# Vector engine's top-k selection: how its steps are issued across the projection slots

A Trainium2 kernel in raw Bass, reviewed for correctness before it was run.

## The reference

~~~python
import jax, jax.numpy as jnp
from jax import lax
import numpy as np
D_MODEL = 1024
BATCH = 1
SEQ = 256
DEPTH = 1
DEC_BATCH = 8
DEC_SEQ = 4
PAST_LEN = 256
PAGE_SIZE = 128
HEAD_DIM = 64
H_A = 8
HKV_A = 1
G_A = H_A // HKV_A
H_IDX = 8
D_IDX = 64
TOPK_A_MAX = 256
H_B = 8
HKV_B = 2
G_B = H_B // HKV_B
MOBA_BLOCK = 256
TOPK_B = 3
D_FF = 2752
ROPE_THETA = 10000.0
EPS = 1e-6
Q_BLOCK = 128
W_QA = H_A * HEAD_DIM
W_KA = HKV_A * HEAD_DIM
W_VA = HKV_A * HEAD_DIM
W_QI = H_IDX * D_IDX
W_KI = D_IDX
W_WI = H_IDX
W_QB = H_B * HEAD_DIM
W_KB = HKV_B * HEAD_DIM
W_VB = HKV_B * HEAD_DIM
N_IN = W_QA + W_KA + W_VA + W_QI + W_KI + W_WI + W_QB + W_KB + W_VB + 2 * D_MODEL
kernel_name = "hybrid_dsa_moba_macaron_step"
def rms_norm(x, g):
    xf = x.astype(jnp.float32)
    y = xf * lax.rsqrt(jnp.mean(xf * xf, axis=-1, keepdims=True) + EPS)
    return (y * g.astype(jnp.float32)).astype(x.dtype)
def rope(x, pos):
    half = x.shape[-1] // 2
    inv = ROPE_THETA ** (-jnp.arange(half, dtype=jnp.float32) / half)
    ang = pos.astype(jnp.float32)[:, None] * inv[None, :]
    cos = jnp.cos(ang)[:, None, :]
    sin = jnp.sin(ang)[:, None, :]
    xf = x.astype(jnp.float32)
    x1, x2 = xf[..., :half], xf[..., half:]
    return jnp.concatenate([x1 * cos - x2 * sin, x2 * cos + x1 * sin], axis=-1).astype(x.dtype)
def swiglu(x, w_in, w_out):
    hu = x @ w_in
    g, u = hu[..., :D_FF], hu[..., D_FF:]
    return (jax.nn.silu(g) * u) @ w_out
def split_cols(z):
    sizes = (W_QA, W_KA, W_VA, W_QI, W_KI, W_WI, W_QB, W_KB, W_VB, D_MODEL, D_MODEL)
    outs, start = [], 0
    for s in sizes:
        outs.append(z[..., start:start + s])
        start += s
    return outs
def project(h, pos, w_in, q_norm_a, k_norm_a, q_norm_b, k_norm_b, gate_bias):
    b, t, _ = h.shape
    qa, ka, va, qi, ki, wi, qb, kb, vb, ga, gb = split_cols(h @ w_in)
    return {
        "qa": rope(rms_norm(qa.reshape(b, t, H_A, HEAD_DIM), q_norm_a), pos),
        "ka": rope(rms_norm(ka.reshape(b, t, HKV_A, HEAD_DIM), k_norm_a), pos),
        "va": va.reshape(b, t, HKV_A, HEAD_DIM),
        "qi": rope(qi.reshape(b, t, H_IDX, D_IDX), pos),
        "ki": rope(ki.reshape(b, t, 1, D_IDX), pos).reshape(b, t, D_IDX),
        "wi": wi * (H_IDX ** -0.5),
        "qb": rope(rms_norm(qb.reshape(b, t, H_B, HEAD_DIM), q_norm_b), pos),
        "kb": rope(rms_norm(kb.reshape(b, t, HKV_B, HEAD_DIM), k_norm_b), pos),
        "vb": vb.reshape(b, t, HKV_B, HEAD_DIM),
        "ga": ga + gate_bias[:D_MODEL],
        "gb": gb + gate_bias[D_MODEL:],
    }
def dsa_attend(qa, qi, wi, pos, ka, va, ki, k_sel):
    n_q = qa.shape[0]
    n_keys = ka.shape[0]
    s = jnp.einsum('qhd,sd->qhs', qi.astype(jnp.float32), ki.astype(jnp.float32)) * (D_IDX ** -0.5)
    score = jnp.einsum('qh,qhs->qs', wi.astype(jnp.float32), jax.nn.relu(s))
    key_pos = jnp.arange(n_keys)
    score = jnp.where(key_pos[None, :] <= pos[:, None], score, -jnp.inf)
    _, sel = lax.top_k(score, k_sel)
    valid = sel <= pos[:, None]
    ks = ka[sel]
    vs = va[sel]
    qg = qa.reshape(n_q, HKV_A, G_A, HEAD_DIM)
    logits = jnp.einsum('qngd,qknd->qngk', qg, ks).astype(jnp.float32) * (HEAD_DIM ** -0.5)
    logits = jnp.where(valid[:, None, None, :], logits, -jnp.inf)
    p = jax.nn.softmax(logits, axis=-1).astype(vs.dtype)
    return jnp.einsum('qngk,qknd->qngd', p, vs).reshape(n_q, H_A * HEAD_DIM)
def moba_attend(qb, pos, kb_blocks, vb_blocks, kb_mean):
    n_q = qb.shape[0]
    n_blk = kb_blocks.shape[0]
    qg = qb.reshape(n_q, HKV_B, G_B, HEAD_DIM)
    own = pos // MOBA_BLOCK
    gate = jnp.einsum('qngd,jnd->qngj', qg.astype(jnp.float32), kb_mean)
    past = jnp.arange(n_blk)[None, :] < own[:, None]
    gate = jnp.where(past[:, None, None, :], gate, -jnp.inf)
    n_top = min(TOPK_B, n_blk)
    _, sel = lax.top_k(gate, n_top)
    sel_ok = sel < own[:, None, None, None]
    own_b = jnp.broadcast_to(own[:, None, None, None], sel.shape[:-1] + (1,))
    blocks = jnp.concatenate([sel, own_b.astype(sel.dtype)], axis=-1)
    blk_ok = jnp.concatenate([sel_ok, jnp.ones(own_b.shape, dtype=bool)], axis=-1)
    kvh = jnp.arange(HKV_B)[None, :, None, None]
    ks = kb_blocks.transpose(2, 0, 1, 3)[kvh, blocks]
    vs = vb_blocks.transpose(2, 0, 1, 3)[kvh, blocks]
    key_pos = blocks[..., None] * MOBA_BLOCK + jnp.arange(MOBA_BLOCK)
    mask = blk_ok[..., None] & (key_pos <= pos[:, None, None, None, None])
    logits = jnp.einsum('qngd,qngjkd->qngjk', qg, ks).astype(jnp.float32) * (HEAD_DIM ** -0.5)
    logits = jnp.where(mask, logits, -jnp.inf)
    shp = logits.shape
    p = jax.nn.softmax(logits.reshape(shp[:3] + (-1,)), axis=-1).reshape(shp).astype(vs.dtype)
    return jnp.einsum('qngjk,qngjkd->qngd', p, vs).reshape(n_q, H_B * HEAD_DIM)
def seq_attend(qa, qi, wi, qb, pos, ka, va, ki, kb, vb, k_sel):
    n_keys = ka.shape[0]
    n_blk = -(-n_keys // MOBA_BLOCK)
    pad = n_blk * MOBA_BLOCK - n_keys
    kb_blocks = jnp.pad(kb, ((0, pad), (0, 0), (0, 0))).reshape(n_blk, MOBA_BLOCK, HKV_B, HEAD_DIM)
    vb_blocks = jnp.pad(vb, ((0, pad), (0, 0), (0, 0))).reshape(n_blk, MOBA_BLOCK, HKV_B, HEAD_DIM)
    kb_mean = jnp.mean(kb_blocks.astype(jnp.float32), axis=1)
    n_q = qa.shape[0]
    qblk = Q_BLOCK if n_q % Q_BLOCK == 0 else n_q
    nqb = n_q // qblk
    def blk(a):
        return a.reshape((nqb, qblk) + a.shape[1:])
    def step(args):
        qa_, qi_, wi_, qb_, pos_ = args
        return (dsa_attend(qa_, qi_, wi_, pos_, ka, va, ki, k_sel),
                moba_attend(qb_, pos_, kb_blocks, vb_blocks, kb_mean))
    oa, ob = lax.map(step, (blk(qa), blk(qi), blk(wi), blk(qb), blk(pos)))
    return oa.reshape(n_q, H_A * HEAD_DIM), ob.reshape(n_q, H_B * HEAD_DIM)
def mix_group(t, ka, va, ki, kb, vb, pos, k_sel):
    def per_seq(args):
        qa, qi, wi, qb, ka_, va_, ki_, kb_, vb_ = args
        return seq_attend(qa, qi, wi, qb, pos, ka_, va_, ki_, kb_, vb_, k_sel)
    return lax.map(per_seq, (t["qa"], t["qi"], t["wi"], t["qb"], ka, va, ki, kb, vb))
def merge(t, oa, ob, w_up_a, w_up_b, w_out):
    m = jax.nn.sigmoid(t["ga"]) * (oa @ w_up_a) + jax.nn.sigmoid(t["gb"]) * (ob @ w_up_b)
    return m @ w_out
def gather_pages(pool, page_table):
    g = pool[page_table]
    return g.reshape((page_table.shape[0], -1) + pool.shape[2:])
def setup_inputs(seed: int = 0) -> dict:
    key = jax.random.key(seed)
    ks = jax.random.split(key, 32)
    n_pages = PAST_LEN // PAGE_SIZE
    n_used = DEC_BATCH * n_pages
    n_pool = n_used + n_used // 4
    def nrm(k, shape, scale=1.0):
        return jax.random.normal(k, shape, jnp.float32) * scale
    def gain(k, shape):
        return 1.0 + 0.01 * jax.random.normal(k, shape, jnp.float32)
    page_table = jax.random.permutation(ks[7], n_pool)[:n_used].reshape(DEC_BATCH, n_pages).astype(jnp.int32)
    return {
        "x_prompt": nrm(ks[0], (BATCH, SEQ, D_MODEL)),
        "x_sample": nrm(ks[1], (DEC_BATCH, DEC_SEQ, D_MODEL)),
        "cache_k_a": nrm(ks[2], (DEPTH, n_pool, PAGE_SIZE, HKV_A, HEAD_DIM)),
        "cache_v_a": nrm(ks[3], (DEPTH, n_pool, PAGE_SIZE, HKV_A, HEAD_DIM)),
        "cache_kidx_a": nrm(ks[4], (DEPTH, n_pool, PAGE_SIZE, D_IDX)),
        "cache_k_b": nrm(ks[5], (DEPTH, n_pool, PAGE_SIZE, HKV_B, HEAD_DIM)),
        "cache_v_b": nrm(ks[6], (DEPTH, n_pool, PAGE_SIZE, HKV_B, HEAD_DIM)),
        "page_table": page_table,
        "ffn1_norm": gain(ks[8], (DEPTH, D_MODEL)),
        "ffn1_w_in": nrm(ks[9], (DEPTH, D_MODEL, 2 * D_FF), D_MODEL ** -0.5),
        "ffn1_w_out": nrm(ks[10], (DEPTH, D_FF, D_MODEL), D_FF ** -0.5),
        "mix_norm": gain(ks[11], (DEPTH, D_MODEL)),
        "w_in": nrm(ks[12], (DEPTH, D_MODEL, N_IN), D_MODEL ** -0.5),
        "q_norm_a": gain(ks[13], (DEPTH, HEAD_DIM)),
        "k_norm_a": gain(ks[14], (DEPTH, HEAD_DIM)),
        "q_norm_b": gain(ks[15], (DEPTH, HEAD_DIM)),
        "k_norm_b": gain(ks[16], (DEPTH, HEAD_DIM)),
        "gate_bias": nrm(ks[17], (DEPTH, 2 * D_MODEL), 0.01),
        "w_up_a": nrm(ks[18], (DEPTH, H_A * HEAD_DIM, D_MODEL), (H_A * HEAD_DIM) ** -0.5),
        "w_up_b": nrm(ks[19], (DEPTH, H_B * HEAD_DIM, D_MODEL), (H_B * HEAD_DIM) ** -0.5),
        "w_out": nrm(ks[20], (DEPTH, D_MODEL, D_MODEL), D_MODEL ** -0.5),
        "ffn2_norm": gain(ks[21], (DEPTH, D_MODEL)),
        "ffn2_w_in": nrm(ks[22], (DEPTH, D_MODEL, 2 * D_FF), D_MODEL ** -0.5),
        "ffn2_w_out": nrm(ks[23], (DEPTH, D_FF, D_MODEL), D_FF ** -0.5),
    }
def reference(x_prompt, x_sample, cache_k_a, cache_v_a, cache_kidx_a, cache_k_b, cache_v_b, page_table,
              ffn1_norm, ffn1_w_in, ffn1_w_out, mix_norm, w_in, q_norm_a, k_norm_a, q_norm_b, k_norm_b,
              gate_bias, w_up_a, w_up_b, w_out, ffn2_norm, ffn2_w_in, ffn2_w_out):
    seq = x_prompt.shape[1]
    n_new = x_sample.shape[1]
    past_len = page_table.shape[1] * cache_k_a.shape[2]
    pos_p = jnp.arange(seq, dtype=jnp.int32)
    pos_s = past_len + jnp.arange(n_new, dtype=jnp.int32)
    k_sel_p = min(TOPK_A_MAX, seq // 4)
    k_sel_s = min(TOPK_A_MAX, (past_len + n_new) // 4)
    names = ("ka", "va", "ki", "kb", "vb")
    rows_p = {n: [] for n in names}
    rows_s = {n: [] for n in names}
    xp, xs = x_prompt, x_sample
    for l in range(DEPTH):
        xp = xp + 0.5 * swiglu(rms_norm(xp, ffn1_norm[l]), ffn1_w_in[l], ffn1_w_out[l])
        xs = xs + 0.5 * swiglu(rms_norm(xs, ffn1_norm[l]), ffn1_w_in[l], ffn1_w_out[l])
        tp = project(rms_norm(xp, mix_norm[l]), pos_p, w_in[l], q_norm_a[l], k_norm_a[l],
                     q_norm_b[l], k_norm_b[l], gate_bias[l])
        ts = project(rms_norm(xs, mix_norm[l]), pos_s, w_in[l], q_norm_a[l], k_norm_a[l],
                     q_norm_b[l], k_norm_b[l], gate_bias[l])
        oa, ob = mix_group(tp, tp["ka"], tp["va"], tp["ki"], tp["kb"], tp["vb"], pos_p, k_sel_p)
        xp = xp + merge(tp, oa, ob, w_up_a[l], w_up_b[l], w_out[l])
        def with_past(pool, new):
            return jnp.concatenate([gather_pages(pool[l], page_table).astype(new.dtype), new], axis=1)
        oa, ob = mix_group(ts, with_past(cache_k_a, ts["ka"]), with_past(cache_v_a, ts["va"]),
                           with_past(cache_kidx_a, ts["ki"]), with_past(cache_k_b, ts["kb"]),
                           with_past(cache_v_b, ts["vb"]), pos_s, k_sel_s)
        xs = xs + merge(ts, oa, ob, w_up_a[l], w_up_b[l], w_out[l])
        xp = xp + 0.5 * swiglu(rms_norm(xp, ffn2_norm[l]), ffn2_w_in[l], ffn2_w_out[l])
        xs = xs + 0.5 * swiglu(rms_norm(xs, ffn2_norm[l]), ffn2_w_in[l], ffn2_w_out[l])
        for n in names:
            rows_p[n].append(tp[n])
            rows_s[n].append(ts[n])
    return (xp, xs,
            jnp.stack(rows_p["ka"]), jnp.stack(rows_p["va"]), jnp.stack(rows_p["ki"]),
            jnp.stack(rows_p["kb"]), jnp.stack(rows_p["vb"]),
            jnp.stack(rows_s["ka"]), jnp.stack(rows_s["va"]), jnp.stack(rows_s["ki"]),
            jnp.stack(rows_s["kb"]), jnp.stack(rows_s["vb"]))
_drawn_inputs = setup_inputs
def setup_inputs(seed=0):
    import zlib
    import numpy as np
    out = dict(_drawn_inputs(seed))
    spreads = {}
    factors = {'ffn1_norm': 7.722,
     'mix_norm': 4.898,
     'q_norm_a': 52.953,
     'k_norm_a': 32.371,
     'q_norm_b': 56.998,
     'k_norm_b': 22.032,
     'gate_bias': 64.0,
     'ffn2_norm': 42.088}
    for name, (base, spread) in spreads.items():
        noise = np.random.default_rng([zlib.crc32(name.encode()), seed]).standard_normal(out[name].shape)
        drawn = base * np.exp(spread * noise) if base else spread * noise
        out[name] = __import__('jax').numpy.asarray(drawn.astype(out[name].dtype))
    for name, factor in factors.items():
        out[name] = (out[name] * factor).astype(out[name].dtype)
    return out
~~~

## The kernel before

This version passed the check below.

Parts that the change does not touch are left out, as marked.

~~~python
from contextlib import ExitStack
import numpy as np
import concourse.bass as bass
from concourse import mybir
F32 = mybir.dt.float32
F32R = mybir.dt.float32r
BF16 = mybir.dt.bfloat16
I32 = mybir.dt.int32
ALU = mybir.AluOpType
ACT = mybir.ActivationFunctionType
AX = mybir.AxisListType.X
P = 128
EPS = 1e-6
ROPE_THETA = 10000.0
NEG = -float(2.0 ** 100)
TAKEN = -3.0e38
TAKEN_LIMIT = -2.0e38
NP_TOK, N_SEQ, N_NEW = 256, 8, 4
NS_TOK = N_SEQ * N_NEW
N = NP_TOK + NS_TOK
PAST = 256
PAGE = 128
NPG = PAST // PAGE
HD = 64
HEADS = 8
TOPK_PROMPT = NP_TOK // 4
TOPK_SAMPLE = (PAST + N_NEW) // 4
NK_S = PAST + NS_TOK
D = 1024
KB = D // P
DFF = 2752
FB = -(-DFF // P)
FTAIL = DFF - (FB - 1) * P
TC = 256
NR, NU = 3, 4
AHEAD = NU
C_ID, C_SWAP, C_BLK, C_ONE = 0, P, 2 * P, 3 * P
C_COS, C_SIN = 4 * P, 4 * P + N
C_CAUSAL = C_SIN + N
C_MASKS = C_CAUSAL + 2 * P
C_EXP = C_MASKS + NK_S
C_EXPT = C_EXP + 2 * P
C_HSEL = C_EXPT + 2 * NS_TOK
C_ALL = C_HSEL + HEADS
def shape_constants():
# ... lines 46 to 48 left out
    pos = np.concatenate([np.arange(NP_TOK), np.tile(PAST + np.arange(N_NEW), N_SEQ)]).astype(np.float32)
    ang = (pos[None, :] * inv[:, None]).astype(np.float32)
    c[:, C_COS:C_COS + N] = np.tile(np.cos(ang), (4, 1))
    c[:, C_SIN:C_SIN + N] = np.tile(np.concatenate([-np.sin(ang), np.sin(ang)]), (2, 1))
# ... lines 53 to 57 left out
    keys = np.arange(2 * P)
    c[:, C_CAUSAL:C_CAUSAL + 2 * P] = np.where(keys[None, :] <= P + p[:, None], 0.0, NEG)
    b, t = np.arange(NS_TOK) // N_NEW, np.arange(NS_TOK) % N_NEW
    c[:NS_TOK, C_MASKS + PAST:C_MASKS + NK_S] = np.where(
        (b[:, None] == b[None, :]) & (t[None, :] <= t[:, None]), 0.0, NEG)
    rb, rh, rt = p // 32, p % 32 // N_NEW, p % N_NEW
    for g in range(2):
# ... lines 65 to 67 left out
    c[:, C_HSEL:C_HSEL + HEADS] = rh[:, None] == np.arange(HEADS)[None, :]
    return c
def weight_plan():
    tiles, units, first = [], [], {}
# ... lines 72 to 115 left out
    qbh = [((s * HD), HD, qb + (m + 4 * s) * HD) for m in range(4) for s in range(2)]
    at = lambda m, a: [(a + qbh[2 * m + s][0], HD, qbh[2 * m + s][2]) for s in range(2)]
    one((0, HD, va), (HD, HEADS, wi), *at(0, P))
    one(*at(1, 0), *at(2, P))
    one(*at(3, 0), (P, P, wqa))
    one((0, TC, wqa + P))
    one((0, P, wqa + 3 * P), (P, P, ga))
    for g in range(7):
        one((0, TC, ga + P + g * TC))
    one((0, P, ga + 15 * P))
    base = first["P"][0]
    for u in range(U_END):
        units.append((base + u // 2, (u % 2) * P, HD + HEADS if u == U_VW else P, KB))
    first["U"] = len(tiles), len(units)
    for c in range(D // TC):
        n = len(tiles)
        tiles.append([(0, P, 0, 4, 0, TC, "w_up_a", 0, c * TC)]
                     + [(s * HD, HD, 4, 4, 0, TC, "w_up_b", s * 4 * HD, c * TC) for s in range(2)])
        units.extend((n, m * P, P, KB) for m in range(2))
    first["O"] = len(tiles), len(units)
    for c in range(D // TC):
        n = len(tiles)
        tiles.append([(0, P, 0, KB, 0, TC, "w_out", 0, c * TC)])
        units.extend((n, m * P, P, KB) for m in range(2))
    ffn(2)
    return tiles, units, first
U_QI, U_KA, U_KI, U_KB, U_VB, U_VW, U_QB, U_QA, U_GATE, U_END = 0, 4, 5, 6, 7, 8, 9, 13, 17, 33
NORMED = [U_KA, U_KB] + list(range(U_QB, U_QA + 4))
LAST_QUERY = {U_KB: 0, U_QB + 3: 1, U_QA + 3: 2}
ROTATED = [u for u in range(U_GATE) if u not in (U_VB, U_VW)]
GAIN_OF = {U_KA: 41, U_KB: 43} | {u: 42 for u in range(U_QB, U_QB + 4)} | {u: 40 for u in range(U_QA, U_QA + 4)}
GAIN_ROWS = 44
IDX, MOBA, DSA = 0, 1, 2
N_STEPS = 24
STEPS_OF_SLOT = {12 + i: [2 * i, 2 * i + 1] for i in range(4)} | {u: [u - 9] for u in range(17, U_END)}
KEY_SLOTS = {u: (2 * u - 2, 2 * u - 1) for u in range(1, 7)}
TOK_SLOT = 11
ROT_DELAY = 3
CHORE_SLOT, CHORES_PER_SLOT = 20, 3
def step_kind(m):
    kind, a = divmod(m, 8)
    return (kind, 1, a) if a < 4 else (kind, 0, a - 4) if a < 6 else (kind, 2, a - 6)
def step_heads(form, i):
    return (i // 2, [2 * (i % 2), 2 * (i % 2) + 1], 2 * P) if form == 1 else (i, [0, 1, 2, 3], P)
def out_group(m):
    kind, form, i = step_kind(m)
    g = (kind - 1) * 3 + {1: 0, 0: 1, 2: 2}[form]
    return g, i == {1: 3, 0: 1, 2: 1}[form]
def build(nc, a, o):
    tiles, units, first = weight_plan()
    landed, total = [], [0] * NR
    for n, t in enumerate(tiles):
        total[n % NR] += 16 * len(t)
        landed.append(total[n % NR])
    tile_split = [0] * len(tiles)
    for v, u in enumerate(units):
        tile_split[u[0]] = v + 1
    ctx = ExitStack()
    with ctx:
        sems = {}
        def sem(name):
            sems[name] = ctx.enter_context(nc.semaphore(name))
            return sems[name]
        here = [-(-nc.sbuf_base // 128) * 128]
        def sb(name, shape, dt=F32, at=None):
            size = int(np.prod(shape[1:])) * (2 if dt == BF16 else 4)
            where = here[0] if at is None else at
            t = nc.alloc_sbuf_tensor_at(name, shape, dt, offset=where)
            if at is None:
                here[0] += -(-size // 32) * 32
            return t, where
        def new(name, shape, dt=F32):
            return sb(name, shape, dt)[0]
        raw = new("raw", [P, NR, KB, TC])
        whi = new("whi", [P, NU, KB, P], F32R)
# ... lines 191 to 195 left out
        hlo = new("hlo", [P, FB, N], F32R)
        blk = lambda i: at_h + i * N * 4
        xtok, _ = sb("xtok", [P, 3, D], at=at_h)
        qi, _ = sb("qi", [P, 4, N], at=blk(0))
# ... lines 200 to 207 left out
        roots, _ = sb("roots", [P, 2, N], at=blk(41))
        masksb, _ = sb("masksb", [NS_TOK, NK_S], BF16, at=blk(43))
        expb, _ = sb("expb", [NS_TOK, 2 * P], BF16, at=blk(43) + 2 * NK_S)
        kt, at_kt = sb("kt", [P, 3, N_SEQ, PAST])
        ytok, _ = sb("ytok", [P, 3, D], at=at_kt)
# ... lines 213 to 236 left out
        qz = new("qz", [P, 3, 2 * P])
        acc1 = new("acc1", [P, 2 * P])
        acc0 = new("acc0", [P, P])
        acc_s = new("acc_s", [NS_TOK, NK_S])
        best = new("best", [P, 8])
        sel1 = new("sel1", [P, 2 * P], BF16)
        sel0 = new("sel0", [P, P], BF16)
        sel_s = new("sel_s", [NS_TOK, NK_S], BF16)
        nmax = new("nmax", [P, 4 * N_STEPS])
        rsum = new("rsum", [P, 4 * N_STEPS])
# ... lines 247 to 250 left out
        wexp = new("wexp", [P, 2, NS_TOK])
        assert here[0] <= nc.sbuf_usable_end and end_kraw <= nc.sbuf_usable_end, (here, end_kraw, nc.sbuf_usable_end)
        ps = [ctx.enter_context(nc.psum_tensor(f"ps{i}", [P, 512], F32)) for i in range(8)]
        zloc = ([qi[:, i, :] for i in range(4)] + [kv[:, i, :] for i in range(5)]
                + [qb[:, i, :] for i in range(4)] + [qa[:, i, :] for i in range(4)])
        KT_OF = {IDX: 0, MOBA: 1, DSA: 2}
        Q_OF = {IDX: qi, MOBA: qb, DSA: qa}
        K_OF = {IDX: kv[:, 1, :], MOBA: kv[:, 2, :], DSA: kv[:, 0, :]}
        c_ = lambda at, n, rows_=P: cst[0:rows_, at:at + n]
        raw_in = [sem(f"raw_in{i}") for i in range(NR)]
        (tail_in, x_in, x_rest_in, const_in, consts_in, rows_in, ptab_in, pages_in, out_done) = [sem(s) for s in
# ... lines 262 to 278 left out
        pv_done, out_hi, out_lo = [sem(s) for s in "pv_done out_hi out_lo".split()]
        idx_acc, score_ps, score_ready, sel_ready = [sem(s) for s in "idx_acc score_ps score_ready sel_ready".split()]
        (up_b_done, sig_ready, a_gated, b_gated, m_scaled, m_hi, m_lo, o_evac) = [sem(s) for s in
            "up_b_done sig_ready a_gated b_gated m_scaled m_hi m_lo o_evac".split()]
        yT_done, y_ready = [sem(s) for s in "yT_done y_ready".split()]
        dve_chain, pool_chain = [sem(s) for s in "dve_chain pool_chain".split()]
        LOOP_TILES, LOOP_UNITS, LOOP_PAIRS = 6, 12, 6
        G_LOOPS = FB // 2 // 3
        G_HEAD = 2
        D_LOOPS = D // TC // 2
        FIRST_SPLITS = {4: (0,), 7: (1,), 8: (2, 3)}
        MS_AFTER = (2, 1)
        MS_BANK = (7, 0, 7)
        BANKS_FREE = 3
        DOWN_FREE = 3
        TAIL_IN = 33
        UP_A_BANK = (0, 1, 4, 5)
        UP_B_BANK = (7, 6, 2, 3)
        KEYS_BANK = (3, 0)
        def landed_per_turn(n):
            return landed[n + LOOP_TILES] - landed[n]
        def keys_of(g):
            return kt[:, g // 4, :, :].rearrange("p b k -> p (b k)")[:, (g % 4) * 512:(g % 4 + 1) * 512]
        def index_among(u, those):
            return those.index(u)
        def sample_columns(ap, kind, s):
            order = "p (b s m t) -> p s m b t" if kind == MOBA else "p (b m s t) -> p s m b t"
            return ap.rearrange(order, b=N_SEQ, m=4, s=2, t=N_NEW)[:, s]
        def z_bank(u):
            return (6, 7, 1, 2)[u] if u < 4 else 6 + u % 2
        def last_of_bank(u):
            return u - 2 if u >= 6 else u - 4
        def out_views(t, bank, kind, form):
            if form < 2:
                return [(t[:, :, form * P:(form + 1) * P], bank[:, :].rearrange("p (m q) -> p m q", m=4))]
            halves = [slice(s * HD, (s + 1) * HD) for s in range(2)]
            return [(t[h, :, NP_TOK:N].rearrange("p m (b t) -> p m b t", t=N_NEW),
                     sample_columns(bank[h, 0:2 * P], kind, s)) for s, h in enumerate(halves)]
        block = ctx.enter_context(nc.Block())
        @block.sync
        def _(sp):
            def load(n, it=None, turns=1):
                if n >= NR:
                    free = max(tile_split[n - NR + LOOP_TILES * i] - LOOP_UNITS * i for i in range(turns))
                    free = free if it is None else free + LOOP_UNITS * it
                    sp.wait_ge(w_hi, free)
# ... lines 325 to 366 left out
        def _(pool):
            pool_ops = [0]
            def squares(r, ready, base):
                n = pool_ops[0]
                for k in range(KB + 1):
                    if k < KB:
# ... lines 373 to 375 left out
                        dst = sq_block[k % 2] if k else ssq
                        nc.gpsimd.tensor_tensor(dst, x[:, k, :], x[:, k, :], ALU.mult).then_inc(pool_chain, 1)
                    if k >= 2:
                        pool.wait_ge(pool_chain, n + 2 * k - 2)
# ... lines 380 to 412 left out
            def weigh(m):
# ... lines 414 to 418 left out
                r = rinv[:, 4 * m:4 * m + nh].unsqueeze(2).to_broadcast([P, nh, w])
                nc.gpsimd.tensor_tensor(pv, pv, r, ALU.mult).then_inc(probs_ready, 1)
            for u in range(U_END):
                if u - 1 != NORMED[-1]:
# ... lines 423 to 425 left out
                if u - ROT_DELAY in ROTATED:
                    i = index_among(u - ROT_DELAY, ROTATED)
                    z = zloc[u - ROT_DELAY]
                    pool.wait_ge(swapped, i + 1)
                    nc.gpsimd.tensor_tensor(z, z, c_(C_COS, N), ALU.mult).then_inc(rot_cos, 1)
                    pool.wait_ge(rot_cos, i + 1)
                    pool.wait_ge(rot_ready, i + 1)
                    nc.gpsimd.tensor_tensor(z, z, rot_tmp[:, i % 2, :], ALU.add).then_inc(z_final, 1)
                    if u - ROT_DELAY in LAST_QUERY:
                        pool.wait_ge(z_final, i + 1)
# ... lines 436 to 439 left out
                if u - 1 in NORMED:
                    i = index_among(u - 1, NORMED)
                    pool.wait_ge(zg_ready, i + 1)
                    pool.wait_ge(zrstd_ready, i + 1)
                    nc.gpsimd.tensor_tensor(zloc[u - 1], zloc[u - 1], roots[:, i % 2, :], ALU.mult).then_inc(zn_ready, 1)
                if u == TOK_SLOT:
                    pool.wait_ge(tok_ready, 3)
# ... lines 447 to 641 left out
        def _(dve):
            chained = [0]
            def link(ins):
                chained[0] += 1
                ins.then_inc(dve_chain, 1)
# ... lines 647 to 659 left out
            for c in (40, 42):
                nc.vector.tensor_scalar(gains[:, c:c + 1], gains[:, c:c + 1], HD ** -0.5, None, ALU.mult).then_inc(scaled_gains, 1)
            def scale(r, k, ready, base, it=0):
                dve.wait_ge(ready, base + k + 1 + 4 * it)
# ... lines 664 to 667 left out
                else:
                    at, g = bass.ds(4 * it + k, 1), bass.ds(4 * it + 8 * r + k, 1)
                    dve.wait_ge(n_lo, KB * r + k - 1 + 4 * it)
                nc.vector.tensor_scalar(tmp[:, k % 2, :, :], x[:, at, :], gains[:, g], None, ALU.mult).then_inc(scaled, 1)
            def norm_lo(r, k, it=0):
                dve.wait_ge(n_hi, KB * r + k + 1 + 4 * it)
# ... lines 674 to 676 left out
            def inverse_rms(r):
                dve.wait_ge(root_ready, r + 1)
                link(nc.vector.reciprocal(rstd[:], rms))
            for k in range(KB + 1):
                if k < KB:
# ... lines 682 to 686 left out
            dve.wait_ge(consts_in, 16)
            nc.vector.tensor_copy(idb[:], c_(C_ID, P)).then_inc(masks_ready, 1)
            nc.vector.tensor_copy(causalb[:], c_(C_CAUSAL, 2 * P)).then_inc(masks_ready, 1)
            def pair(f, p, it=0):
                v = first[f"G{f}"][1] + 2 * p + 1
# ... lines 692 to 703 left out
                nc.vector.tensor_tensor(act_tmp[0:w, p % 2, 0, :], bank[0:w, 0:N], rstd[0:w, :],
                                        ALU.mult).then_inc(gate_scaled, 1)
                if gp >= 2:
                    dve.wait_ge(h_lo, gp - 1 + LOOP_PAIRS * it)
                nc.vector.tensor_tensor(tmp[0:w, p % 2, 0, :], up_bank[up, 0:N], rstd[up, :],
                                        ALU.mult).then_inc(pair_free, 1)
                if p not in (0, FB - 2):
                    split_lo(v - 1 + AHEAD, it)
                dve.wait_ge(silu_done, gp + 1 + LOOP_PAIRS * it)
                dve.wait_ge(pair_free, gp + 1 + BANKS_FREE + LOOP_PAIRS * it)
                nc.vector.tensor_tensor(tmp[0:w, p % 2, 0, :], act_tmp[0:w, p % 2, 0, :], tmp[0:w, p % 2, 0, :],
                                        ALU.mult).then_inc(prod_ready, 1)
                if p not in (0, FB - 2):
                    split_lo(v + AHEAD, it)
                dve.wait_ge(h_hi, gp + 1 + LOOP_PAIRS * it)
# ... lines 719 to 724 left out
                    pair(f, p)
                with dve.Fori(0, G_LOOPS) as it:
                    for p in range(G_HEAD, G_HEAD + LOOP_PAIRS):
                        pair(f, p, it)
                for p in range(G_HEAD + G_LOOPS * LOOP_PAIRS, FB):
                    pair(f, p)
            def down_turn(f, it, q0=0):
                v0 = first[f"D{f}"][1] + 6 * q0
                for j in range(LOOP_UNITS):
                    q, i = divmod(j, 6)
                    if i >= 4:
                        m = i - 4
                        dve.wait_ge(unit_done, v0 + j + 1 + LOOP_UNITS * it)
                        k = 2 * (q0 + q) + m
                        xk = x[:, k:k + 1, :] if isinstance(it, int) else x[:, bass.ds(4 * it + k, 1), :]
                        bank = ps[(6, 4)[q % 2] + m]
                        nc.vector.scalar_tensor_tensor(xk, bank[:, 0:N].unsqueeze(1), 0.5, xk, ALU.mult, ALU.add)\
                            .then_inc(down_evac, 1)
                        if f == 1:
                            scale(1, k, down_evac, DOWN_FREE, it)
                            norm_lo(1, k, it)
                    if f == 1 and i == 4:
                        continue
                    if f == 1 and i == 5:
                        split_lo(v0 + j - 1 + AHEAD, it)
                    if v0 + j + AHEAD < len(units):
                        split_lo(v0 + j + AHEAD, it)
                    if f == 2 and i == 2 and q0 + q:
                        for k in (2 * (q0 + q) - 2, 2 * (q0 + q) - 1):
                            y_out(k)
            gate_up(1)
            with dve.Fori(0, D_LOOPS) as it:
                down_turn(1, it)
            nc.vector.tensor_copy(masksb[:], c_(C_MASKS, NK_S, NS_TOK)).then_inc(masks_ready, 1)
            nc.vector.tensor_copy(expb[:], c_(C_EXP, 2 * P, NS_TOK)).then_inc(masks_ready, 1)
            vp = first["P"][1]
            def top_k(work, rounds, final, mask, kind_final):
                r = work.shape[0]
                def one_round(n):
                    link(nc.vector.max(best[0:r, :], work[:]))
                    if n == rounds - 1 and kind_final:
                        link(nc.vector.memset(best[0:r, kind_final:8], TAKEN))
                    link(nc.vector.match_replace(work[:], best[0:r, :], work[:], TAKEN))
                def finish():
                    link(nc.vector.tensor_scalar(work[:], work[:], TAKEN_LIMIT, NEG, ALU.is_gt, ALU.mult))
                    nc.vector.tensor_tensor(final[:], work[:], mask, ALU.add).then_inc(sel_ready, 1)
                return [lambda n=n: one_round(n) for n in range(rounds)] + [finish]
            chores = (top_k(acc1, TOPK_PROMPT // 8, sel1, c_(C_CAUSAL, 2 * P), 0)
                      + top_k(acc0, TOPK_PROMPT // 8, sel0, c_(C_CAUSAL + P, P), 0)
                      + top_k(acc_s, -(-TOPK_SAMPLE // 8), sel_s, c_(C_MASKS, NK_S, NS_TOK), TOPK_SAMPLE % 8))
            def attend(m):
                if 8 <= m < N_STEPS:
                    kind, form, i = step_kind(m)
                    nh, w = {1: (2, 2 * P), 0: (4, P), 2: (1, NK_S)}[form]
                    dve.wait_ge(logits_done, m + 1)
                    nc.vector.tensor_reduce(nmax[:, 4 * m:4 * m + nh], ps[m % 2][:, 0:nh * w].rearrange("p (h k) -> p h k", h=nh),
                                            AX, ALU.max, negate=True).then_inc(max_done, 1)
                if m == 8:
                    dve.wait_ge(score_ps, 2)
                    nc.vector.tensor_tensor(acc_s[:], ps[3][0:NS_TOK, 0:NK_S], c_(C_MASKS, NK_S, NS_TOK), ALU.add)\
                        .then_inc(score_ready, 1)
                    dve.wait_ge(score_ready, 1)
            def attend_late(m):
                if m < 6:
                    kind, form, i = step_kind(m)
                    half, blocks, w = step_heads(form, i)
                    acc = acc1 if form == 1 else acc0
                    mask = c_(C_CAUSAL, 2 * P) if form == 1 else c_(C_CAUSAL + P, P)
                    dve.wait_ge(soft_done, m + 1)
                    for j, b in enumerate(blocks):
                        h = 2 * b + half
                        ins = nc.vector.scalar_tensor_tensor(
                            acc[:], probs[:, m % 2, j * w:(j + 1) * w], wi_p[:, form, h:h + 1],
                            mask if i == 0 and j == 0 else acc[:], ALU.mult, ALU.add)
                        if j == len(blocks) - 1:
                            ins.then_inc(idx_acc, 1)
                            dve.wait_ge(idx_acc, m + 1)
                        else:
                            link(ins)
                if 8 <= m < N_STEPS:
                    nh = {1: 2, 0: 4, 2: 1}[step_kind(m)[1]]
                    dve.wait_ge(soft_done, m + 1)
                    nc.vector.reciprocal(rinv[:, 4 * m:4 * m + nh], rsum[:, 4 * m:4 * m + nh]).then_inc(rinv_ready, 1)
            def outputs_lo(m):
                if 8 <= m - 2 < N_STEPS and out_group(m - 2)[1]:
                    g = out_group(m - 2)[0]
                    kind, form, _ = step_kind(m - 2)
                    dve.wait_ge(out_hi, g + 1)
                    lo_t, hi_t = (blo, bhi) if kind == MOBA else (alo, ahi)
                    for (dst, src), (hi, _) in zip(out_views(lo_t, ps[5 - g % 2], kind, form),
                                                   out_views(hi_t, ps[5 - g % 2], kind, form)):
                        ins = nc.vector.tensor_tensor(dst, src, hi.bitcast(F32), ALU.subtract)
                    ins.then_inc(out_lo, 1)
            for u in range(U_END):
                for m in STEPS_OF_SLOT.get(u, []):
                    attend(m)
                if u >= CHORE_SLOT:
                    for _ in range(CHORES_PER_SLOT):
                        if chores:
                            chores.pop(0)()
                late = [m for m in STEPS_OF_SLOT.get(u, []) if m < 8 or u - 1 == NORMED[-1]]
                for m in STEPS_OF_SLOT.get(u, []):
                    if m not in late:
                        attend_late(m)
                if u == 0:
                    split_lo(vp + AHEAD)
                    inverse_rms(1)
                dve.wait_ge(unit_done, vp + u + 1)
                bank = ps[z_bank(u)]
                if u < U_GATE:
                    w = units[vp + u][2]
                    nc.vector.tensor_tensor(zloc[u][0:w], bank[0:w, 0:N], rstd[0:w, :], ALU.mult).then_inc(z_ready, 1)
                else:
                    nc.vector.tensor_tensor(gates[:, u - U_GATE, :], bank[:, 0:N], rstd[:], ALU.mult).then_inc(z_ready, 1)
                if u:
                    split_lo(vp + u + AHEAD)
                for m in STEPS_OF_SLOT.get(u, []):
                    outputs_lo(m)
                if u - ROT_DELAY in ROTATED:
                    i = index_among(u - ROT_DELAY, ROTATED)
                    dve.wait_ge(swapped, i + 1)
                    if i >= 2:
                        dve.wait_ge(z_final, i - 1)
                    nc.vector.tensor_tensor(rot_tmp[:, i % 2, :], ps[4][:, 0:N], c_(C_SIN, N), ALU.mult).then_inc(rot_ready, 1)
                for m in late:
                    attend_late(m)
                if u - 1 in NORMED:
                    i = index_among(u - 1, NORMED)
                    dve.wait_ge(zroot_ready, i + 1)
                    nc.vector.reciprocal(roots[:, i % 2, :], roots[:, i % 2, :]).then_inc(zrstd_ready, 1)
                for g in KEY_SLOTS.get(u, ())[1:2]:
                    dve.wait_ge(keysT_done, g + 1)
                    nc.vector.tensor_copy(keys_of(g), ps[KEYS_BANK[1]][:, :]).then_inc(keysT_dve, 1)
                if u == TOK_SLOT:
                    dve.wait_ge(tok_ready, 3)
                    nc.vector.tensor_scalar(wi_p[:], tok[:, 0:2, 448:456], HEADS ** -0.5, HD ** -0.5,
                                            ALU.mult, ALU.mult).then_inc(wi_ready, 1)
                    dve.wait_ge(wi_ready, 1)
                    dve.wait_ge(wexp_ps, 1)
                    hs = c_(C_HSEL, HEADS).unsqueeze(1).to_broadcast([P, 2, HEADS])
                    link(nc.vector.tensor_tensor(wsel[:], ps[3][:, 0:2 * HEADS].rearrange("p (g h) -> p g h", g=2), hs, ALU.mult))
                    link(nc.vector.tensor_reduce(wcol[:], wsel[:], AX, ALU.add))
                    link(nc.vector.tensor_scalar(wcol[:], wcol[:], HEADS ** -0.5, HD ** -0.5, ALU.mult, ALU.mult))
                    for g in range(2):
                        nc.vector.tensor_scalar(wexp[:, g, :], c_(C_EXPT + g * NS_TOK, NS_TOK), wcol[:, g:g + 1], None,
                                                ALU.mult).then_inc(wexp_ready, 1)
            assert not chores
            vu = first["U"][1]
            def merged_lo(j):
                dve.wait_ge(m_hi, j + 1)
                nc.vector.tensor_tensor(mlo[:, j, :], tmp[:, j % 2, 0, :], mhi[:, j, :].bitcast(F32), ALU.subtract).then_inc(m_lo, 1)
            def gate_b(j):
                dve.wait_ge(sig_ready, 2 * j + 2)
                dve.wait_ge(up_b_done, j + 1)
                nc.vector.tensor_tensor(gates[:, 8 + j, :], gates[:, 8 + j, :], ps[UP_B_BANK[j % 4]][:, 0:N],
                                        ALU.mult).then_inc(b_gated, 1)
            gate_b(0)
            gate_b(1)
            outputs_lo(N_STEPS + 1)
            gate_b(2)
            gate_b(3)
            for j in range(8):
                dve.wait_ge(unit_done, vu + j + 1)
                nc.vector.tensor_tensor(gates[:, j, :], gates[:, j, :], ps[UP_A_BANK[j % 4]][:, 0:N],
                                        ALU.mult).then_inc(a_gated, 1)
                dve.wait_ge(a_gated, j + 1)
                dve.wait_ge(b_gated, j + 1)
                nc.vector.tensor_tensor(tmp[:, j % 2, 0, :], gates[:, j, :], gates[:, 8 + j, :], ALU.add).then_inc(m_scaled, 1)
                if j < 6:
                    split_lo(vu + j + AHEAD)
                merged_lo(j)
                if 4 <= j + 1 < 8:
                    gate_b(j + 1)
            for j in (6, 7):
                split_lo(vu + j + AHEAD)
            vo = first["O"][1]
            for j in range(8):
                dve.wait_ge(unit_done, vo + j + 1)
                nc.vector.tensor_tensor(x[:, j, :], ps[7 - j % 2][:, 0:N], x[:, j, :], ALU.add).then_inc(o_evac, 1)
                scale(2, j, o_evac, 0)
                if j < 6:
                    split_lo(vo + j + AHEAD)
                norm_lo(2, j)
# ... lines 908 to 920 left out
        def _(pe):
            def unit(v, out, xs, it=0, kl=None, start=True, stop=True, wait_x=None, done=None, count=1):
# ... lines 923 to 925 left out
                for i, k in enumerate(ks):
# ... lines 927 to 929 left out
                    h, l = whi[0:r, v % NU, k, 0:w], wlo[0:r, v % NU, k, 0:w]
                    nc.tensor.matmul(out[0:w, 0:N], h, hi, start=start and i == 0, stop=False)
                    nc.tensor.matmul(out[0:w, 0:N], h, lo, start=False, stop=False)
                    ins = nc.tensor.matmul(out[0:w, 0:N], l, hi, start=False, stop=stop and done is not False and i == len(ks) - 1)
                if done is not False:
                    ins.then_inc(unit_done if done is None else done, count)
            def tail_block(v, out):
                n, _, _, nk = units[v]
                nc.tensor.matmul(out[:, 0:N], whi[:, v % NU, nk - 1, :], hhi[:, FB - 1, :], start=False, stop=False)
                nc.tensor.matmul(out[:, 0:N], wlo[0:FTAIL, v % NU, nk - 1, :], hhi[0:FTAIL, FB - 1, :],
                                 start=False, stop=True).then_inc(unit_done, 1)
            ident = c_(C_ID, P)
            pe.wait_ge(const_in, 16)
            pe.wait_ge(rows_in, 16)
# ... lines 944 to 956 left out
            def mean_square(r):
                if r == 0:
                    pe.wait_ge(consts_in, 16)
                pe.wait_ge(squares_ready, r + 1)
                nc.tensor.matmul(ps[MS_BANK[r]][:, 0:N], c_(C_ONE, P), ssq, start=True, stop=True).then_inc(ms_done, 1)
            normed = lambda k: (nhi[:, k, :], nlo[:, k, :], P)
            def pair(f, p, it=0, r=None):
                v = first[f"G{f}"][1] + 2 * p
                pe.wait_ge(pair_free, (f - 1) * FB + p + 1 + LOOP_PAIRS * it)
                for g in range(2):
                    wait_x = (lambda k: pe.wait_ge(n_lo, KB * r + k + 1)) if r is not None and g == 0 else None
                    unit(v + g, ps[2 * (p % 3) + g], normed, it, wait_x=wait_x)
                    if p < G_HEAD and 2 * p + g == MS_AFTER[f - 1]:
                        mean_square((0, 2)[f - 1])
            def gate_up(f, r):
# ... lines 972 to 981 left out
            def down_turn(f, it, q0=0, between=None):
                v = first[f"D{f}"][1] + 6 * q0
                for q in range(2):
                    pe.wait_ge(down_evac, KB * (f - 1) + 2 * (q0 + q) + DOWN_FREE - 2 + 4 * it)
                    for t in range(3):
                        pe.wait_ge(h_lo, (f - 1) * FB + min(FB, KB * (t + 1)))
                        for m in range(2):
                            hidden = lambda k, t=t: (hhi[:, KB * t + k, :], hlo[:, KB * t + k, :], P)
                            unit(v + 6 * q + 2 * t + m, ps[(6, 4)[q] + m], hidden, it, start=t == 0, stop=t == 2,
                                 kl=range(KB if t < 2 else FB - 1 - 2 * KB), done=None if t < 2 else False)
# ... lines 992 to 1008 left out
            def logits(m):
                if m < N_STEPS:
# ... lines 1011 to 1014 left out
                    if m == 0:
                        pe.wait_ge(tok_ready, 3)
                    if i == 0 and form == 1:
                        pe.wait_ge(z_final, index_among({IDX: U_KI, MOBA: U_QB + 3, DSA: U_QA + 3}[kind], ROTATED) + 1)
                    if form == 2 and i == 0:
                        pe.wait_ge(qz_ready, 2 * (kind + 1))
                        pe.wait_ge(keysT_act, 6)
                        pe.wait_ge(keysT_dve, 6)
                    if m == 8:
                        pe.wait_ge(masks_ready, 5)
                    if kind == DSA and i == 0:
                        pe.wait_ge(sel_ready, {1: 1, 0: 2, 2: 3}[form])
                    k_new = K_OF[kind]
                    if form == 2:
                        if kind != IDX:
                            nc.tensor.matmul(bank[:, 0:NK_S], expb[:, i * P:(i + 1) * P],
                                             masksb[:] if kind == MOBA else sel_s[:], start=True, stop=False)
                        for b in range(4):
                            s = 4 * i + b
                            nc.tensor.matmul(bank[32 * b:32 * b + 32, 0:PAST], qz[:, kind, 32 * s:32 * s + 32],
                                             kt[:, KT_OF[kind], s, :], start=kind == IDX, stop=kind == IDX)
                        ins = nc.tensor.matmul(bank[:, PAST:NK_S], qz[:, kind, i * P:(i + 1) * P], k_new[:, NP_TOK:N],
                                               start=kind == IDX, stop=True)
                    else:
                        half, blocks, w = step_heads(form, i)
                        if kind != IDX:
                            mask = ((causalb[:] if kind == MOBA else sel1[:]) if form == 1
                                    else (causalb[:, P:2 * P] if kind == MOBA else sel0[:]))
                            nh = len(blocks)
                            nc.tensor.matmul(bank[:, :].rearrange("p (h k) -> p h k", h=nh), idb[:],
                                             mask.unsqueeze(1).to_broadcast([P, nh, w]), start=True, stop=False)
                        rows_ = slice(half * HD, (half + 1) * HD)
                        for j, b in enumerate(blocks):
# ... lines 1048 to 1118 left out
            for u in range(U_END):
# ... lines 1120 to 1130 left out
                if u >= 4:
                    pe.wait_ge(z_ready, last_of_bank(u) + 1)
                wait_x = (lambda k: pe.wait_ge(n_lo, KB + k + 1)) if u == 0 else None
                unit(vp + u, ps[z_bank(u)], normed, wait_x=wait_x)
                if u == 0:
                    mean_square(1)
                if u - 1 in NORMED:
                    i = index_among(u - 1, NORMED)
                    pe.wait_ge(zsq_ready, i + 1)
                    if i:
                        pe.wait_ge(zroot_ready, i)
                    nc.tensor.matmul(ps[5][:, 0:N], c_(C_BLK, P), act_tmp[:, i % 2, 0, :], start=True, stop=True).then_inc(zms_done, 1)
                if u - ROT_DELAY in ROTATED:
                    i = index_among(u - ROT_DELAY, ROTATED)
                    if u - ROT_DELAY in NORMED:
                        pe.wait_ge(zn_ready, index_among(u - ROT_DELAY, NORMED) + 1)
                    if i:
                        pe.wait_ge(rot_ready, i)
                    nc.tensor.matmul(ps[4][:, 0:N], c_(C_SWAP, P), zloc[u - ROT_DELAY], start=True, stop=True).then_inc(swapped, 1)
                if u == TOK_SLOT:
                    pe.wait_ge(tok_ready, 3)
# ... lines 1152 to 1184 left out
            for j in range(8):
                if j >= 2:
                    pe.wait_ge(o_evac, j - 1)
                else:
                    pe.wait_ge(b_gated, 5 + j)
                wait_x = (lambda k: pe.wait_ge(m_lo, k + 1)) if j == 0 else None
                unit(vo + j, ps[7 - j % 2], lambda k: (mhi[:, k, :], mlo[:, k, :], P), wait_x=wait_x)
            gate_up(2, 2)
            def y_T(k):
# ... lines 1194 to 1207 left out
INPUTS = ("x_prompt x_sample cache_k_a cache_v_a cache_kidx_a cache_k_b cache_v_b page_table ffn1_w_in "
          "ffn1_w_out w_in w_up_a w_up_b w_out ffn2_w_in ffn2_w_out").split()
WIDE_GAINS = "ffn1_norm mix_norm ffn2_norm gate_bias".split()
HEAD_GAINS = "q_norm_a k_norm_a q_norm_b k_norm_b".split()
LAYER_WEIGHTS = "ffn1_w_in ffn1_w_out w_in w_up_a w_up_b w_out ffn2_w_in ffn2_w_out".split()
def kernel(**inputs):
# ... lines 1214 to 1217 left out
    for name in INPUTS:
        v = np.ascontiguousarray(inputs[name])
        arrays[f"in_{name}"] = v
        a[name] = nc.dram_tensor(f"in_{name}", v.shape, mybir.dt.from_np(v.dtype), kind="ExternalInput").ap()
# ... lines 1222 to 1224 left out
    rows += [np.tile(np.asarray(inputs[n]).reshape(1, HD), (1, 2)) for n in HEAD_GAINS]
    arrays["in_gain_rows"] = np.ascontiguousarray(np.concatenate(rows))
    a["gain_rows"] = nc.dram_tensor("in_gain_rows", (GAIN_ROWS, P), F32, kind="ExternalInput").ap()
    arrays["in_constants"] = shape_constants()
    a["constants"] = nc.dram_tensor("in_constants", (P, C_ALL), F32, kind="ExternalInput").ap()
# ... lines 1230 to 1234 left out
    for name, shape in returned:
        t = nc.dram_tensor(f"out_{name}", shape, F32, kind="ExternalOutput").ap()
# ... lines 1237 to 1245 left out
~~~

## The change

The three top-k searches over the index scores (two prompt query blocks and the samples) run on the Vector engine in small steps placed between projection units. The change replaces the list of deferred closures, popped three at a time, by a table of searches and a function `search_step(c)` that emits step `c` directly. Each slot from `SEARCH_SLOT` on asks for its own three step numbers, so the place of every step follows from arithmetic on `u`. The instructions and their order are meant to stay as they were.

~~~diff
--- before.py
+++ after.py
@@ -150,9 +150,9 @@
 STEPS_OF_SLOT = {12 + i: [2 * i, 2 * i + 1] for i in range(4)} | {u: [u - 9] for u in range(17, U_END)}
 KEY_SLOTS = {u: (2 * u - 2, 2 * u - 1) for u in range(1, 7)}
 TOK_SLOT = 11
 ROT_DELAY = 3
-CHORE_SLOT, CHORES_PER_SLOT = 20, 3
+SEARCH_SLOT, SEARCH_STEPS = 20, 3
 def step_kind(m):
     kind, a = divmod(m, 8)
     return (kind, 1, a) if a < 4 else (kind, 0, a - 4) if a < 6 else (kind, 2, a - 6)
 def step_heads(form, i):
@@ -757,22 +757,23 @@
                 down_turn(1, it)
             nc.vector.tensor_copy(masksb[:], c_(C_MASKS, NK_S, NS_TOK)).then_inc(masks_ready, 1)
             nc.vector.tensor_copy(expb[:], c_(C_EXP, 2 * P, NS_TOK)).then_inc(masks_ready, 1)
             vp = first["P"][1]
-            def top_k(work, rounds, final, mask, kind_final):
-                r = work.shape[0]
-                def one_round(n):
-                    link(nc.vector.max(best[0:r, :], work[:]))
-                    if n == rounds - 1 and kind_final:
-                        link(nc.vector.memset(best[0:r, kind_final:8], TAKEN))
-                    link(nc.vector.match_replace(work[:], best[0:r, :], work[:], TAKEN))
-                def finish():
-                    link(nc.vector.tensor_scalar(work[:], work[:], TAKEN_LIMIT, NEG, ALU.is_gt, ALU.mult))
-                    nc.vector.tensor_tensor(final[:], work[:], mask, ALU.add).then_inc(sel_ready, 1)
-                return [lambda n=n: one_round(n) for n in range(rounds)] + [finish]
-            chores = (top_k(acc1, TOPK_PROMPT // 8, sel1, c_(C_CAUSAL, 2 * P), 0)
-                      + top_k(acc0, TOPK_PROMPT // 8, sel0, c_(C_CAUSAL + P, P), 0)
-                      + top_k(acc_s, -(-TOPK_SAMPLE // 8), sel_s, c_(C_MASKS, NK_S, NS_TOK), TOPK_SAMPLE % 8))
+            searches = ((acc1, TOPK_PROMPT // 8, sel1, c_(C_CAUSAL, 2 * P), 0),
+                        (acc0, TOPK_PROMPT // 8, sel0, c_(C_CAUSAL + P, P), 0),
+                        (acc_s, -(-TOPK_SAMPLE // 8), sel_s, c_(C_MASKS, NK_S, NS_TOK), TOPK_SAMPLE % 8))
+            def search_step(c):
+                for work, rounds, final, mask, last_count in searches:
+                    r = work.shape[0]
+                    if 0 <= c < rounds:
+                        link(nc.vector.max(best[0:r, :], work[:]))
+                        if c == rounds - 1 and last_count:
+                            link(nc.vector.memset(best[0:r, last_count:8], TAKEN))
+                        link(nc.vector.match_replace(work[:], best[0:r, :], work[:], TAKEN))
+                    if c == rounds:
+                        link(nc.vector.tensor_scalar(work[:], work[:], TAKEN_LIMIT, NEG, ALU.is_gt, ALU.mult))
+                        nc.vector.tensor_tensor(final[:], work[:], mask, ALU.add).then_inc(sel_ready, 1)
+                    c -= rounds + 1
             def attend(m):
                 if 8 <= m < N_STEPS:
                     kind, form, i = step_kind(m)
                     nh, w = {1: (2, 2 * P), 0: (4, P), 2: (1, NK_S)}[form]
@@ -817,12 +818,11 @@
                     ins.then_inc(out_lo, 1)
             for u in range(U_END):
                 for m in STEPS_OF_SLOT.get(u, []):
                     attend(m)
-                if u >= CHORE_SLOT:
-                    for _ in range(CHORES_PER_SLOT):
-                        if chores:
-                            chores.pop(0)()
+                if u >= SEARCH_SLOT:
+                    for c in range(SEARCH_STEPS * (u - SEARCH_SLOT), SEARCH_STEPS * (u - SEARCH_SLOT + 1)):
+                        search_step(c)
                 late = [m for m in STEPS_OF_SLOT.get(u, []) if m < 8 or u - 1 == NORMED[-1]]
                 for m in STEPS_OF_SLOT.get(u, []):
                     if m not in late:
                         attend_late(m)
@@ -867,9 +867,8 @@
                     link(nc.vector.tensor_scalar(wcol[:], wcol[:], HEADS ** -0.5, HD ** -0.5, ALU.mult, ALU.mult))
                     for g in range(2):
                         nc.vector.tensor_scalar(wexp[:, g, :], c_(C_EXPT + g * NS_TOK, NS_TOK), wcol[:, g:g + 1], None,
                                                 ALU.mult).then_inc(wexp_ready, 1)
-            assert not chores
             vu = first["U"][1]
             def merged_lo(j):
                 dve.wait_ge(m_hi, j + 1)
                 nc.vector.tensor_tensor(mlo[:, j, :], tmp[:, j % 2, 0, :], mhi[:, j, :].bitcast(F32), ALU.subtract).then_inc(m_lo, 1)
~~~

## The check

The check is the build for the chip, then a run in the instruction-level simulator with its race detector on. The run must end, and the outputs must be finite and agree with the reference within bounds. The ways it can end:

A. it passes
B. a data race: two accesses to the same memory (SBUF, PSUM or DRAM) that nothing orders, a PSUM bank conflict among them
C. a semaphore race: a wait that different increments can meet, or an increment or clear that is not ordered with a wait and can change what the wait sees
D. deadlock or hang: instructions wait on each other for ever, whether the build finds the cycle, the simulator stops, or the run times out
E. NaN or inf turns up in an output or on the way
F. wrong values: finite, but they differ from the reference by more than the check allows
G. a read of memory that was never written or still holds another tile's data, or an access out of bounds
H. the build refuses the kernel: no space, an operand or instruction that the hardware rules do not allow, or a check of the builder such as low-precision accumulation
I. the chip stops the program with an error

## The review, before the run

The edit touches one engine's instruction generation. The main question is whether `search_step` emits the same stream, in the same slots, as the popped closures did.

**Step numbering.** `TOPK_PROMPT` is 64, so the first two searches have 8 rounds and a finish, 9 steps each. `TOPK_SAMPLE` is 65, so the third has `-(-65 // 8)` = 9 rounds and a finish, 10 steps. The total is 28. In `search_step`, `c -= rounds + 1` subtracts 9, then 9.
- Search 0 owns c = 0..7 and finishes at 8.
- Search 1 owns 9..16 and finishes at 17.
- Search 2 owns 18..26 and finishes at 27.

A step that belongs to an earlier search goes negative afterwards: 8 becomes -1, then -10. The guard `0 <= c < rounds` rejects these, and `c == rounds` cannot hold for a negative value. Nothing changes `c` between the two tests of one search, so no step emits both a round and a finish.

**Slots.** `range(SEARCH_STEPS * (u - SEARCH_SLOT), SEARCH_STEPS * (u - SEARCH_SLOT + 1))` gives 0,1,2 at u = 20 and 27,28,29 at u = 29. Slots 20..32 offer 39 numbers. Numbers 28..38 reach search 2 as 10..20, above its 9 rounds, and emit nothing. The removed `assert not chores` therefore guarded a condition that still holds.

**Partial last round.** `last_count` is `TOPK_SAMPLE % 8` = 1. The memset of `best[0:r, 1:8]` falls on local c = 8 of search 2, between `max` and `match_replace`, as before. It is zero for the prompt searches, so no memset appears there.

**Semaphores.** `dve_chain` takes 17 + 17 + 20 = 54 links in these steps, the same as the closures gave, because `link` counts when the instruction is emitted. `sel_ready` is raised three times, at c = 8, 17 and 27, in slots 22, 25 and 29. PE waits for 1, 2 and 3 before steps 16, 20 and 22. DVE first blocks on `logits_done` for those at `attend` in slots 25, 29 and 31, so each selection is issued earlier. No cycle appears.

**Buffers.**
- `acc1` and `acc0` are completed by steps 0..5 in slots 12..14, each followed by `dve.wait_ge(idx_acc, m + 1)`.
- `acc_s` is written at step 8 in slot 17, followed by `dve.wait_ge(score_ready, 1)`. All three precede slot 20.
- `best` is shared, but `max`, memset and `match_replace` each go through `link`. The next search's `max` comes after the previous linked instructions.
- The closing `tensor_tensor` is not linked. It reads its own `work` and the mask and writes its own `final`; later steps use another accumulator. This is as before.

**Position in the slot.** Steps still come after `attend(m)` and before `attend_late` and the projection evacuation, so no other wait moves against them.

**Python scope.** `c` is a parameter of `search_step`, and it is decremented locally, so the caller's loop is unaffected. `c_` is a different name. The earlier `for c in (40, 42)` uses its value at once. Nothing is deferred any more, so late binding of a loop variable cannot occur. The table's views come from the same `c_` calls with the same arguments.

**Shapes, memory, numerics.** Operands, dtypes, offsets, `TAKEN`, `TAKEN_LIMIT` and `NEG` are unchanged. No allocation, DMA or PSUM bank is touched.

**Least trusted place.** The rename of `CHORE_SLOT, CHORES_PER_SLOT` deserves the least trust: a use in an omitted line would raise a name error at build. Both visible uses are in the DVE slot loop and both were converted. These constants describe only that engine's filler work, so another use is unlikely. The subtraction by `rounds + 1` comes next, and the numbers above close it.

Chances: A 96%, B 0.5%, C 0.5%, D 0.8%, E 0.2%, F 0.8%, G 0.2%, H 0.9%, I 0.1%.

Forecast: A.

## The result

The version passed the check.

## Why

The change holds because `search_step` emits the same Vector instructions, in the same slots and order, as the popped closures did. The version before it passed, and outside the rewritten search and the lines that call it, none of the shown lines that feed or consume the selections was altered.

**Numbering.** The searches have 8, 8 and 9 rounds, each with one finish: 9 + 9 + 10 = 28 steps. `c -= rounds + 1` gives search 0 the numbers 0..8, search 1 9..17 and search 2 18..27.

The guard `if 0 <= c < rounds:` keeps a step of an earlier search, now negative, out of later ones. With only `c < rounds`, search 1 would run a round at every c from 0 to 16. That is 17 rounds of 8 over 128 keys instead of 64 selections, so the values would be wrong (not run).

**Slots.** The range over `SEARCH_STEPS * (u - SEARCH_SLOT)` gives three numbers per slot. Step 27 falls in slot 29, where the old list also ran out. Numbers 28..38 match nothing.

Capacity matters more now that `assert not chores` is gone. With `SEARCH_STEPS` at 2, slots 20..32 would offer 26 numbers and step 27 would never be emitted. `sel_ready` would stop at 2. In code order the Vector engine's wait on `logits_done` for step 22 sits in slot 31, and no later slot would raise the count. PE would wait for 3 before those logits and the Vector engine would wait for PE (not run). The old assert would have stopped that at build.

**Selections and their reader.** PE waits with `pe.wait_ge(sel_ready, {1: 1, 0: 2, 2: 3}[form])`. The increments ride on the three `final[:]` writes at c = 8, 17 and 27, in slots 22, 25 and 29. The matching `attend` waits for steps 16, 20 and 22 are in slots 25, 29 and 31.

**Accumulators and `best`.** `acc1`, `acc0` and `acc_s` are complete before slot 20, behind the waits on `idx_acc` and `score_ready`. Every access to the shared `best` goes through `link`, in 51 of the 54 links; the other three are the closing `tensor_scalar` instructions, as before. The memset to `TAKEN` still sits between `max` and `match_replace` in the last sample round, where `last_count` is 1. Moved after `match_replace`, it would let 72 sample keys be taken instead of 65 (not run).

**Names.** `c` is a parameter, so the caller's loop is untouched. The build succeeded, so no executed line still uses the old constant names.

**What is not settled.** The pass does not compare the two instruction streams. The rest of `link` and the PE slot loop around `logits` are partly left out, so their part rests on both versions having passed. No variant with a slip was run.

## On a chip

The Trainium skill's page "VectorE: DVE Perf Modes" says that back-to-back Vector instructions do not make a read after write safe on silicon without a semaphore. A simulator pass does not measure this, so the chain from `max` through `match_replace` to the closing `tensor_tensor` relies on `link`, whose body is only partly shown. No chip run is shown.

## The review in hindsight

The forecast was right. The deciding step was counting 28 steps, giving each search its interval of numbers, and placing the three finishes in slots 22, 25 and 29 by arithmetic on `u`. The counts of 54 links and three `sel_ready` increments then confirmed that the totals had not moved.

One argument was thinner than its conclusion. "No cycle appears" was drawn from the Vector engine's waits on `logits_done` alone. The Vector engine also waits on PE through `unit_done`, and PE could block on `sel_ready` before a projection unit that the Vector engine needs first. What closes this is the unchanged order of the stream together with the earlier pass. The review noted under "Position in the slot" that no other wait moves, but did not use it there.

The review called the condition of the removed assert one that "still holds", which is true for 28 steps against 39. It did not say that later edits to the constants now lose that guard at build.

## What to carry to other kernels

When a queue of deferred work is replaced by computed step numbers, list the interval each job owns and check both ends of the guard, the total against the capacity, and the slot of every semaphore increment. If the emitted stream is the same in the same slots and nothing else changed, the ordering is that of the earlier version, with any fault it had. When an assert that work was used up is removed, redo its count by hand, since a step that is never issued can leave a waiting engine short of an increment.
